# A change to a kernel

A Trainium2 kernel in raw Bass. Each change is traced through the code before it is run; then its result is given, and at the end why.

## The inputs

From the reference program:

~~~python
D_MODEL = 1024
BATCH = 1
SEQ = 512
DEPTH = 2
GRID_W = 64
CTX_LEN = 256
Q_BLOCK = 128
EPS = 1e-6
ROPE_BASE = 10000.0
H_A = 8
Q_LORA = 384
KV_LORA = 256
NOPE_A = 64
ROPE_A = 32
V_A = 64
H_B = 4
DH_B = 64
V_B = 2 * DH_B
D_FF = 2816
CONV_W = 3
QKV_B = H_B * 2 * DH_B
IN_W = Q_LORA + KV_LORA + ROPE_A + 3 * QKV_B + 2 * D_MODEL
A_HEADS = 8
HEAD_DIM = 64
A_WIDTH = A_HEADS * HEAD_DIM
IDX_HEADS = 4
IDX_DIM = 64
TOPK_MAX = 256
ATTN_SCALE = HEAD_DIM ** -0.5
IDX_SCALE = (IDX_DIM ** -0.5) * (IDX_HEADS ** -0.5)
ROPE_THETA = 500000.0
ROT_DIM = HEAD_DIM // 4
B_HEADS = 4
B_DK = 32
B_DV = 64
B_KWIDTH = B_HEADS * B_DK
B_VWIDTH = B_HEADS * B_DV
GATE_RANK = 16
GATE_TAU = 16.0
CHUNK = 64
POOL_WINDOWS = (2, 4, 8, 16)
C_GROUPS = 4
C_GROUP_DIM = 64
C_WIDTH = C_GROUPS * C_GROUP_DIM
MIX_WIDTH = A_WIDTH + B_VWIDTH + C_WIDTH
IN_WIDTH = sum(SPLIT_SIZES)
CONV_WIDTH = 3
_drawn_inputs = setup_inputs
def setup_inputs(seed=0):
    out = dict(first_inputs(seed))
    for name, value in second_inputs(seed + 1).items():
        if name != "x":
            out[name + "_2"] = value
    return out
def setup_inputs(seed=0):
    import zlib
    import numpy as np
    out = dict(_drawn_inputs(seed))
    spreads = {}
    factors = {'g_mix': 5.568,
     'g_ffn': 3.047,
     'g_q': 8.0,
     'g_kv': 8.0,
     'lam_q1': 4.593,
     'lam_k1': 4.801,
     'lam_q2': 4.577,
     'lam_k2': 5.167,
     'g_sub': 4.843,
     'conv_b': 4.653,
     'b_gate_2': 8.0,
     'gla_norm_g_2': 5.886,
     'norm2_g_2': 2.749,
     'conv_b_2': 6.677,
     'final_norm_g_2': 2.842}
    for name, (base, spread) in spreads.items():
        noise = np.random.default_rng([zlib.crc32(name.encode()), seed]).standard_normal(out[name].shape)
        drawn = base * np.exp(spread * noise) if base else spread * noise
        out[name] = __import__('jax').numpy.asarray(drawn.astype(out[name].dtype))
    for name, factor in factors.items():
        out[name] = (out[name] * factor).astype(out[name].dtype)
    return out
~~~

## The kernel

This version passes the check below. Parts that the changes do not touch are left out, as marked.

~~~python
import math
import numpy as np
import concourse.bass as bass
import concourse.mybir as mybir
from concourse.alu_op_type import AluOpType as ALU
P = 128
D = 1024
DC = D // P
CTX, SEQ = 256, 512
TOK = CTX + SEQ
LAYERS = 2
EPS = 1e-6
# ... lines 13 to 21 left out
HEADS, HD = 8, 64
IDX_HEADS = 4
TOPK = min(256, SEQ // 4)
IDX_SCALE = (HD ** -0.5) * (IDX_HEADS ** -0.5)
ROPE_THETA, ROT = 500000.0, 16
GLA_HEADS, DK, DV = 4, 32, 64
# ... lines 28 to 31 left out
QT = SEQ // P
# ... lines 33 to 92 left out
    return sum(len(range(slot, len(tiles), slots)) for tiles, slots in zip(ADA_GROUPS[1:group], ADA_SLOTS[1:])
               if slot < slots)
class Count:
    def __init__(self, n=0):
        self.n, self.i, self.per = n, None, 0
    def add(self, k=1):
        self.n += k
        return self
    def now(self, back=0, times=1):
        v = (self.n - back) * times
        return v if self.i is None else self.i * (self.per * times) + v
# ... lines 104 to 123 left out
LAT = [(CTX, SEQ)]
def roped(tiles):
    events, pending = [], None
    for name, groups, rope in tiles:
        events += [("gemm", name, g) for g in groups]
        if pending is not None:
            events.append(("rot", pending, None))
        pending = name if rope else None
    if pending is not None:
# ... lines 133 to 148 left out
    after = {("qr", 0): ("dq", 3), ("qr", 1): ("qr", 0), ("qn", 0): ("qr", 1)}
# ... lines 150 to 185 left out
            at += 1
        slots[at].append(piece)
        done += w
    return [slots[2 * i:2 * i + 2] for i in range(len(steps))]
def key_fills(l):
    units = []
    for m in range(H_B):
        units += tile_of(("dk", m), BOTH)
        if m:
            units.insert(len(units) - 1, ("rot", ("dk", m - 1), None))
    return laid_out(units + [("rot", ("dk", H_B - 1), None)], l, True)
def gate_fills(l):
    return laid_out([e for m in range(DC) for e in tile_of(("ga", m), groups_of(l))], l, False)
def closes_slab(name, g):
    kind, m = name
    if kind in ("qr", "qn"):
        return g == LAT[0] and Q_TILES.index(name) % 2 == 1
    return g == LAT[0] and (kind != "kn" or m == H_A // 2 - 1)
def indexed(t):
    return [("idx", (t, h), None) for h in range(IDX_HEADS)]
def plain(*names):
    return [("gemm", name, g) for name in names for g in LAT]
GATE_ROW, KEY_ROW = 32, 64
IN2_INDEX = (plain(("qi", 0), ("qi", 1), "kgw") + [("rot", ("qi", 0), None), ("rot", ("qi", 1), None)]
             + plain(("uc", 0)) + [("rot", "ki", None), ("turn", "wi", None)])
IN2_PLAIN = (plain(("uc", 1)) + indexed(1) + plain("qb") + indexed(2) + plain("kb") + indexed(3)
             + plain(("rb", 0), ("rb", 1)) + [("gate", "z", None)])
# ... lines 213 to 219 stand in the diff
IN2_AT = [LAYERS * (MIX_SLABS + OUT_SLABS) + BOTH_SLABS + FFN_SLABS + l * (IN2_SLABS + OUT_SLABS + FFN_SLABS)
          for l in range(LAYERS)]
POOL_SLABS = [range(n + 5, n + 20) for n in IN2_AT]
OUT2_AT = [n + IN2_SLABS for n in IN2_AT]
FFN2_AT = [n + OUT_SLABS for n in OUT2_AT]
DOWN1_AT = IN2_AT[0] - 3 * DC
OUT1_AT = [MIX_SLABS, 2 * MIX_SLABS + OUT_SLABS + BOTH_SLABS]
DOWN2_AT = [n + 2 * FC for n in FFN2_AT]
SPARE = {2: 114, OUT1_AT[0] + OUT_SLABS + 1: 84, MIX_SLABS + OUT_SLABS + BOTH_SLABS + 1: 116, OUT1_AT[1] + OUT_SLABS + 1: 104,
         OUT2_AT[0] + 2: 24, OUT2_AT[1] + 2: 24}
def place_of(n):
    return (n - sum(e < n for e in SPARE)) % SPLIT_SLOTS
def slab_before(n):
    return max(k for k in range(n - SPLIT_SLOTS - 1, n) if k not in SPARE and place_of(k) == place_of(n))
def passes_over(n, passed):
    if n - SPLIT_SLOTS - 1 in SPARE and n not in passed:
        passed.add(n)
        return True
    return False
def build(nc, wstream, ada_w, c_in, params, x_in, rope_tab, pos_in, cnt_in, ada_first, c_cols, out):
    from contextlib import ExitStack
    ctx = ExitStack()
    with ctx:
        top = [16512]
        def sb(name, shape, dt=F32, at=None):
            n = 4 * int(np.prod(shape[1:]))
            n = -(-n // 32) * 32
            if at is None:
# ... lines 248 to 347 left out
        va = ph("va", 48, [P, QT, 512])
# ... lines 349 to 381 left out
        mix = ph("mix", 0, [P, DC, SEQ])
# ... lines 383 to 385 left out
        pT2 = [ph(f"pT2{i}", 114 + 4 * i, [P, 2, SEQ]) for i in range(2)]
        top8 = ph("top8", 108, [P, 8])
        mix_hl = [ph(f"mix_hl{k}", a, [P, 2, SEQ], F32R) for k, a in enumerate((78, 82, 122, 126, 56, 66, 62, 74))]
        ps = ctx.enter_context(nc.psum_tensor("ps", [P, 8, BANK], F32))
# ... lines 390 to 404 left out
        def sem(name):
            return ctx.enter_context(nc.semaphore(name))
# ... lines 407 to 419 left out
        rows_ready = sem("rows_ready")
        mods_ready = sem("mods_ready")
        mod_ready = sem("mod_ready")
        v_lam = sem("v_lam")
        acc_taken = sem("acc_taken")
        sq_ready = sem("sq_ready")
        sq_summed = sem("sq_summed")
        sums_ready = sem("sums_ready")
        var_ready = sem("var_ready")
        root_ready = sem("root_ready")
        rstd_ready = sem("rstd_ready")
        rstd_spread = sem("rstd_spread")
        full_ready = sem("full_ready")
        hi_ready = sem("hi_ready")
        hl_ready = sem("hl_ready")
        v_step = sem("v_step")
        a_step = sem("a_step")
        x_loaded = sem("x_loaded")
        x_first = sem("x_first")
        rot_done = sem("rot_done")
        rope_in = sem("rope_in")
        far_ready = sem("far_ready")
        conv_done = sem("conv_done")
        silu_done = sem("silu_done")
        merge_done = sem("merge_done")
        gate_ready = sem("gate_ready")
        s_ready = sem("s_ready")
# ... lines 447 to 452 stand in the diff
        o_taken = sem("o_taken")
        gate_ln = sem("gate_ln")
        lev_d = sem("lev_d")
        lev_e = sem("lev_e")
        qk_ready = sem("qk_ready")
        att_ready = sem("att_ready")
        att_off = sem("att_off")
        att_masked = sem("att_masked")
        ang_ready = sem("ang_ready")
        trig_ready = sem("trig_ready")
        idx_ready = sem("idx_ready")
        relu_ready = sem("relu_ready")
        score_step = sem("score_step")
        pool_ready = sem("pool_ready")
        g_step = sem("g_step")
        stored = sem("stored")
        final_ready = sem("final_ready")
        part_ready = sem("part_ready")
        raised_spread = sem("raised_spread")
        rs_ready = sem("rs_ready")
        tab_made = sem("tab_made")
        gl_scaled = sem("gl_scaled")
        qk_scaled = sem("qk_scaled")
        rb_scaled = sem("rb_scaled")
        search_on = sem("search_on")
        pooled = {}
        block = ctx.enter_context(nc.Block())
# ... lines 480 to 560 left out
        def _(pe):
            slab, res, sq, hl = Count(), Count(), Count(), Count()
            items, outs, norms, added = Count(), Count(), Count(), Count()
# ... lines 564 to 568 left out
            def open_acc(n, bank=None):
                res.add()
                if bank is not None:
# ... lines 572 to 575 left out
                if res.n > ACC_BANKS or res.i is not None:
# ... lines 577 to 595 left out
            def norm(segs, sums, heads=1):
                tiles = norm_sums(segs, sums, heads)
                norm_spread(0, tiles, heads)
            def norm_sums(segs, sums, heads=1):
# ... lines 600 to 602 left out
                weight = col("ones") if heads == 1 else col("headsum", 0, P)[:, 0:P:DV]
                tiles = [[c0 + t * P for c0, n in groups for t in range(n // P)] for _, groups in segs]
                count, at = sum(map(len, tiles)), 0
                for j, ((K, _), columns) in enumerate(zip(segs, tiles)):
# ... lines 607 to 612 left out
                    for c in columns:
                        o = ps[:, NORM_BANK, at * heads:(at + 1) * heads]
# ... lines 615 to 618 left out
            def norm_spread(first, count, heads=1, signal=rstd_spread):
                pe.wait_ge(rstd_ready, norms.now())
                for t in range(count):
                    j = first + t
                    for h in range(heads):
                        n = P // heads
                        mm = nc.tensor.matmul(ps[h * n:(h + 1) * n, ACC_BANKS + t // QT, (t % QT) * P:(t % QT + 1) * P],
                                              rstd[:, j * heads + h:j * heads + h + 1].to_broadcast([P, n]),
                                              col("ident", 0, P), start=True, stop=True)
                mm.then_inc(signal, 1)
            def wait_hl(n):
                hl.add(n)
                pe.wait_ge(hl_ready, hl.now())
# ... lines 632 to 642 left out
                pe.wait_ge(c_ready, 1)
                pe.wait_ge(block_loaded[b], 16)
                for k in range(DC):
                    r = slice(C_ROWS * (k % 4), C_ROWS * (k % 4) + C_ROWS)
                    mm = nc.tensor.matmul(ps[r, FIRST_BANKS[b], :], ada_c[0][:, k, :], first_w[b][:, k, :], start=k < 4,
                                          stop=k >= 4, tile_position=(0, r.start))
                mm.then_inc(block_summed, 1)
            def pick(b):
                picked.add()
                pe.wait_ge(rows_ready, picked.now())
                for q in range(FIRST_COLS // P):
                    mm = nc.tensor.matmul(ps[:, FIRST_BANKS[b], 2 * q:2 * q + 2], first_rows[b][:, q * P:(q + 1) * P],
                                          col("pick", 0, 2), start=True, stop=True)
                mm.then_inc(mods_ready, 1)
            picked = Count()
            def first_two(groups, act, beside=()):
                ws = [open_slab() for _ in groups]
                accs = [[open_acc(g[1]) for g in gs] for gs in groups]
                for k in range(DC):
                    if 1 <= k <= len(beside):
                        beside[k - 1]()
                    wait_hl(1)
                    for w, os, gs in zip(ws, accs, groups):
                        for o, g in zip(os, gs):
                            mm = product(o, w, k, act(k, g), k == 0, k == DC - 1)
                            if k == DC - 1:
                                mm.then_inc(slab_used if g == gs[-1] else acc_ready, 1)
# ... lines 670 to 675 stand in the diff
                        if s == 0:
# ... lines 677 to 684 stand in the diff
                            wait_hl(1)
                        for o, g in zip(accs[s], groups):
                            mm = product(o, ws[s], order[n], act(order[n], g), False, n == DC - 1)
                            if n == DC - 1:
                                mm.then_inc(slab_used if g == groups[-1] else part_ready, 1)
            def project(events, weight, act, perm, src, fresh=False, norm_step=None, layer=None, at=None,
                        beside=()):
                at, w = dict(at or {}), None
                if fresh:
                    names = [events[0][1], next(n for _, n, _ in events if n != events[0][1])]
                    first = [[g for kind, n, g in events if kind == "gemm" and n == name] for name in names]
                    before = res.n
                    first_two(first, act(names[0]), beside)
                    at = {names[0]: before + len(first[0]), names[1]: res.n}
                    events = events[sum(map(len, first)):]
                for kind, name, g in events:
                    if kind == "gemm":
                        t0, K, opens, closes, last = weight(name)
                        if opens and (name not in at):
                            w = open_slab()
                        gemm(w, t0, K, act(name), g, closes and g == last)
                        at[name] = res.n
                    elif kind == "idx":
                        index_logits(*name)
                    elif kind == "norm":
                        norm_step(name)
                    elif kind == "turn":
# ... lines 712 to 718 left out
                    elif kind == "gate":
# ... lines 720 to 730 left out
            placed = {}
            def mla(l):
                beside = ()
                if l == 0:
# ... lines 735 to 738 left out
                    norm_spread(0, tiles)
# ... lines 740 to 746 left out
                def step(what):
                    if what == "sums":
                        placed["tiles"] = norm_sums([(3, own_tokens(l, G)), (2, BOTH)], sumL[l])
                    elif what == "spread":
                        norm_spread(0, placed["tiles"])
# ... lines 752 to 755 left out
                def weight(name):
                    kind, m = name
                    if kind in ("qr", "qn"):
                        i = Q_TILES.index(name)
                        return 3 * (i % 2), 3, i % 2 == 0, i % 2 == 1, LAT[0]
                    if kind == "kn":
                        return 2 * m, 2, m == 0, m == H_A // 2 - 1, LAT[0]
                    return 0, DC, True, True, LAT[0]
# ... lines 764 to 799 left out
            def attend2(l, two, scores, values, fills):
# ... lines 801 to 812 left out
                def value(i):
                    pe.wait_ge(t_taken, items.now() + maps * (i + 1))
                    if outs.n + i:
                        pe.wait_ge(o_taken, outs.now() + i)
                    values(steps[i], i % 2, 6).then_inc(o_ready, 1)
# ... lines 818 to 842 left out
                outs.add(n)
# ... lines 844 to 956 left out
            def mixed(l):
# ... lines 958 to 982 left out
                for g in G:
                    o = open_acc(g[1])
                    for k in range(DC):
# ... lines 986 to 988 left out
                        elif g == G[-1] and k >= DC - H_B:
# ... lines 990 to 997 left out
                norm_spread(0, tiles // 2)
# ... lines 999 to 1002 left out
                norm_spread(tiles // 2, tiles // 2)
# ... lines 1004 to 1013 left out
                two_products(G, from_first(m_hl[l], l))
# ... lines 1015 to 1030 left out
            def chunk_norm(groups, sums, first=0, busy=True):
# ... lines 1032 to 1036 left out
                norm_spread(0, len(tiles))
                keep_busy(3 if busy else 0)
            def raised_products(two):
                sq.add(2 * DC if two else DC)
                for n in range(3):
                    w, o = open_slab(), open_acc(SEQ)
                    for k in range(DC):
                        if n == 0 and k == 0:
                            wait_hl(DC - 1)
                        elif n == 0 and k == DC - 1:
                            wait_hl(1)
                        elif n == 1 and k == 1:
                            chunk_sums(sumR[0], range(QT), 2 * DC - 3 if two else DC - 1)
                        elif n == 1 and k == 4 and two:
                            chunk_sums(sumR[1], range(QT), 1, QT)
                        elif n == 2 and k == 0:
                            norm_spread(0, 2 * QT if two else QT, signal=raised_spread)
                        mm = product(o, w, k, own(h2)(k, (0, SEQ)), k == 0, k == DC - 1)
                    mm.then_inc(slab_used, 1)
            def ffn(n, raised=False):
# ... lines 1057 to 1059 left out
                else:
                    chunk_norm(LAT, sumN[0], CTX)
# ... lines 1062 to 1078 left out
            def wait_gated(k, chunks):
                if k == 0:
                    wait_hl(chunks - 2)
                elif k >= chunks - 2:
# ... lines 1083 to 1086 left out
            def ffn_both():
                chunk_norm(BOTH, sumN[0])
                for half in range(2):
# ... lines 1090 to 1097 left out
                    for m in range(DC):
                        os = [open_acc(g[1]) for g in BOTH]
                        for k in range(HALF):
# ... lines 1101 to 1105 left out
                            for o, g in zip(os, BOTH):
# ... lines 1107 to 1109 left out
                                elif k == HALF - 1:
# ... lines 1111 to 1115 left out
            def in2(l):
                src = {"qa": qa, "ka": ka, "qi": qi}
                def projections(events, at=None):
                    project(events, lambda name: (0, DC, True, True, LAT[-1]), lambda name: own(h2),
# ... lines 1120 to 1139 left out
            def gla(l):
# ... lines 1141 to 1146 left out
                def products(p):
                    heads = [2 * p, 2 * p + 1]
# ... lines 1149 to 1152 left out
                    for bank, c, lev, j, q0, nq in ((0, P, 0, 0, 2 * P, 2 * P), (1, 0, 0, 1, 2 * P, 2 * P),
                                                    (0, 0, 1, 0, P, P), (0, 3 * P, 1, 2, 3 * P, P)):
                        for h in heads:
                            block_product(h, bank, c, lev, j * P, P, q0, nq)
                    for lev in (4, 2, 3):
                        half = HALVES[lev]
                        for j in range(QT):
                            for k0 in (0,) if lev != 3 else (0, 2 * half):
                                for h in heads:
# ... lines 1162 to 1174 left out
            def gla_values(p):
# ... lines 1176 to 1183 left out
                            nc.tensor.matmul(o[:, (j + 1) * P:SEQ], v, att_off_t[h][:, at:at + (QT - 1 - j) * P],
                                             start=False, stop=False)
                mm.then_inc(o_ready, 1)
            def dsa(l):
                wait_rot()
                n = len(STEPS_2)
                pe.wait_ge(att_off, pairs.now())
                pe.wait_ge(att_masked, pairs.now())
                def scores(i):
                    j, t = STEPS_2[i]
                    if i >= 2:
                        pe.wait_ge(s_max, maps.now() + 2 * (i - 1))
                    for a in range(2):
                        r = slice(HD * a, HD * a + HD)
                        mm = nc.tensor.matmul(ps[:, 2 * (i % 2) + a, 0:(t + 1) * P], qa[r, j, t * P:(t + 1) * P],
                                              ka[r, j, 0:(t + 1) * P], start=True, stop=True)
                    mm.then_inc(s_ready, 1)
                def turn_maps(i):
                    j, t = STEPS_2[i]
                    pe.wait_ge(p_normed, normed.now() + i + 1)
                    if i:
                        pe.wait_ge(t_taken, items.now() + i)
                    for a in range(2):
                        for k in range(t + 1):
                            mm = nc.tensor.transpose(ps[:, 4 + a, k * P:(k + 1) * P], p2[i % 3][:, a, k * P:(k + 1) * P],
                                                     col("ident", 0, P))
                    mm.then_inc(t_ready, 1)
# ... lines 1211 to 1223 stand in the diff
                    gla_values(p)
                outs.add(2)
# ... lines 1226 to 1250 stand in the diff
                if l == 0:
                    lambdas()
                mla(l)
                attn_a(l)
                token_major(h_hl, [t * P for t in range(TOK // P)], 512, 4)
                attn_b(l)
                maps.add(4 * len(steps_of(l)))
                mixed(l)
                ffn_both() if l == 0 else ffn(SEQ)
            for l in range(LAYERS):
                in2(l)
                gla(l)
                dsa(l)
                mixed2(l)
                ffn(SEQ, raised=True)
            chunk_norm(LAT, sumR[0], CTX, busy=False)
        @block.scalar
        def _(act):
            res, acc, slab, sq, full = Count(), Count(), Count(), Count(), Count()
            norms, squared, rots, items, outs = (Count() for _ in range(5))
            merges, steps, idx, spreads = (Count() for _ in range(4))
            cut, passed = Count(), set()
            copy = ACT.Copy
            def take(n, closes, bank=None):
                res.add()
                if closes:
# ... lines 1277 to 1281 left out
                return ps[:, (res.n - 1) % ACC_BANKS if bank is None else bank, 0:n]
            def bring(dst, src, func=copy, closes=False, **kw):
# ... lines 1284 to 1286 left out
            def split_high():
# ... lines 1288 to 1296 left out
                nc.scalar.activation(split_of(n)[:, 0, :], raw[:, n % RAW_SLOTS, :], copy).then_inc(hi_split, 1)
# ... lines 1298 to 1316 left out
            def roots(n, first=0):
                norms.add()
                act.wait_ge(var_ready, norms.now())
                r = rstd[:, first:first + n]
                nc.scalar.activation(r, r, ACT.Sqrt).then_inc(root_ready, 1)
# ... lines 1322 to 1331 left out
            def raise_chunk(m, gains, double=False):
# ... lines 1333 to 1335 left out
                if gains is not None and not double:
                    nc.scalar.activation(h2[:, 0, m, :], xm, ACT.Identity, scale=gains(m)).then_inc(hi_ready, 1)
                for i in range(2 if double else 1):
# ... lines 1339 to 1344 left out
                    if double and i == 0:
                        step(nc.scalar.activation(xm, xm, ACT.Identity, scale=col("g_final", m)))
                        nc.scalar.activation(h2[:, 0, m, :], xm, ACT.Identity, scale=gains(m)).then_inc(hi_ready, 1)
            def take_spread(*dsts):
                spreads.add()
                act.wait_ge(raised_spread, spreads.now())
                for i, dst in enumerate(dsts):
                    ins = nc.scalar.activation(dst[:, :], ps[:, ACC_BANKS + i, :], copy)
                ins.then_inc(rs_ready, 1)
            def highs(chunks, src, dst, groups, shift=None):
                for k in range(chunks):
                    full.add()
                    act.wait_ge(full_ready, full.now())
                    for g in groups:
                        c = slice(g[0], g[0] + g[1])
                        if shift is None:
                            ins = nc.scalar.activation(dst(k)[:, c], src(k)[:, c], copy)
                        else:
                            ins = nc.scalar.activation(dst(k)[:, c], src(k)[:, c], ACT.Identity, bias=shift(k, g))
                    ins.then_inc(hi_ready, 1)
# ... lines 1365 to 1370 left out
            def block_rows(b):
                summed.add()
                act.wait_ge(block_summed, summed.now())
                nc.scalar.activation(first_rows[b][:, :], ps[:, FIRST_BANKS[b], :], copy).then_inc(rows_ready, 1)
# ... lines 1375 to 1377 left out
            def settle(l, kind, name, g, bank=None):
                first = TOK - SEQS[l]
                if kind == "rot":
# ... lines 1381 to 1385 left out
                    elif k >= 2:
                        act.wait_ge(rot_done, k - 1)
                    bring(rot[l][rot_place(l, name, k)][:, :], o)
                else:
# ... lines 1390 to 1395 left out
                    elif kind in ("ckv", "kn", "dk"):
# ... lines 1397 to 1403 left out
            def mla(l):
# ... lines 1405 to 1412 left out
                roots(TOK // P)
# ... lines 1414 to 1426 left out
                for n, (kind, name, g) in enumerate(lora_events(l)):
# ... lines 1428 to 1431 left out
                    elif name == "squares":
                        squares(lambda k: cq[l][:, k, :], 3, [(0, SEQS[l])], sumL[l][0], sqL[l])
                        squares(lambda k: ckv[l][:, k, :], 2, BOTH, sumL[l][1], sqL[l])
                    elif name == "sums":
                        roots((SEQS[l] + TOK) // P)
# ... lines 1437 to 1444 left out
            def attend2(l, two, fills):
# ... lines 1446 to 1455 left out
                def taken(i, a):
                    nk = steps[i][2]
                    act.wait_ge(t_ready, items.now() + maps * i + a + 1)
                    if i >= 2:
                        act.wait_ge(o_ready, outs.now() + i - 1)
                    if l == 0:
                        d, o = (pT[l][i % 2][a] if two else pT_b[i % 2])[:, 0:nk], banks(4, nk)
                    elif i % 2:
# ... lines 1464 to 1466 left out
                    nc.scalar.activation(d, o, copy).then_inc(t_taken, 1)
# ... lines 1468 to 1485 left out
                outs.add(len(steps))
            maxed = Count()
            def attn_a(l):
                attend2(l, True, key_fills(l))
                act.wait_ge(o_taken, outs.now())
                act.wait_ge(rot_done, rots.now())
                for k in range(4):
                    nc.scalar.activation(oA_hl[l][0][k][:, :], qn[l][:, k, :], copy).then_inc(hi_ready, 1)
# ... lines 1494 to 1500 left out
            def token_major(n, width, slabs, dst, scale=None):
                for _ in range(slabs - 1):
                    pass_slab()
                for t in range(n):
                    o, last = take(width, t == n - 1, bank=t if n > ACC_BANKS else None), t == n - 1
                    if scale is None:
# ... lines 1507 to 1509 left out
            def mixed(l):
# ... lines 1511 to 1513 left out
                act.wait_ge(o_taken, outs.now())
# ... lines 1515 to 1533 left out
                roots(H_B * SEQS[l] // P)
# ... lines 1535 to 1560 left out
            def merged_high(l, k):
                act.wait_ge(merge_done, merges.now() + k + 1)
                nc.scalar.activation(m_hl[l][:, 0, k, :], ga[l][:, k, :], copy).then_inc(hi_ready, 1)
            def which(g):
                return slice(0, 1) if g[0] == CTX else slice(1, 2)
            def ffn(l, n):
                roots(n // P)
# ... lines 1568 to 1579 left out
            def gated(m, n):
# ... lines 1581 to 1583 left out
                nc.scalar.activation(g_hl[:, 0, m, 0:n], cb[:, 0:n], copy).then_inc(hi_ready, 1)
            def ffn2(l):
                for m in range(FC):
# ... lines 1587 to 1589 left out
                    if m == 0:
                        roots(QT)
# ... lines 1592 to 1613 left out
            def ffn_both(l):
                roots(TOK // P)
                split_high()
                highs(DC, lambda k: unN[k % 2], lambda k: h2w[:, 0, k, :], BOTH, lambda k, g: mod[:, l, 3 * DC + k, which(g)])
                def tile(m, j):
# ... lines 1619 to 1628 left out
                    nc.scalar.activation(gw_hl[:, 0, m, :], cbw[:, :], copy).then_inc(hi_ready, 1)
# ... lines 1630 to 1653 left out
            def in2(l):
# ... lines 1655 to 1659 left out
                def gemm(name):
                    o = take(SEQ, True)
                    if name == "kgw":
                        nc.scalar.activation(ki[KEY_ROW:P, :], o[KEY_ROW:P, :], copy)
                        nc.scalar.activation(ki[0:P - KEY_ROW, :], o[KEY_ROW:P, :], copy)
                        nc.scalar.activation(wi_rows[0:IDX_HEADS, :], o[0:IDX_HEADS, :], copy, scale=IDX_SCALE)
                        r = slice(GATE_ROW, GATE_ROW + GATE_RANK)
                        bring(wi_rows[r, :], o[r, :], closes=True)
                    elif isinstance(name, str):
                        bring(whole[name][:, :], o, closes=True)
                    elif name[0] == "uc":
                        bring(uc[:, name[1], PAD:], o, closes=True)
                    elif name[0] == "qa":
                        bring(qa[:, name[1], :], o, closes=True, scale=-HD ** -0.5)
                    else:
                        bring(dsts[name[0]][:, name[1], :], o, closes=True)
                def projections(events, j, beside=None):
                    for kind, name, g in events:
                        if kind == "idx":
                            index_relu(*name)
                        elif kind == "gemm":
                            gemm(name)
                        elif kind == "turn":
# ... lines 1683 to 1686 left out
                        elif kind == "gate":
                            bring(z, take(SEQ, False), ACT.Identity, bias=col(f"b_gate{l}"))
                        else:
# ... lines 1690 to 1695 left out
                            if beside is not None:
# ... lines 1697 to 1699 left out
                roots(QT)
                if l == 0:
                    roots(QT, QT)
# ... lines 1703 to 1713 left out
                token_major(QT, 512, 1, lambda t: va[:, t, :], inv)
# ... lines 1715 to 1729 left out
                nc.scalar.activation(relu[t % 2][h][:, 0:nk], ps[:, ACC_BANKS + h, 0:nk], ACT.Relu).then_inc(relu_ready, 1)
            pairs, levels = Count(), Count()
            def mix_high(k):
                nc.scalar.activation(mix_hl[k][:, 0, :], mix[:, k, :], copy).then_inc(hi_ready, 1)
            def gla(l):
                for c in range(2):
                    bring(mix[:, 6 + c, :], take(SEQ, False), ACT.Identity, scale=col(f"pool_scale{l}", c))
                act.wait_ge(acc_taken, res.now())
                act.wait_ge(qk_ready, (l + 1) * 10)
                for k in (6, 7):
                    mix_high(k)
                split_high()
                for p in range(2):
                    pairs.add()
                    act.wait_ge(att_ready, pairs.now())
                    for h in range(2):
                        ins = nc.scalar.activation(att_off_t[2 * p + h][:, :], banks(3 * h, 6 * P), copy)
                    ins.then_inc(att_off, 1)
                act.wait_ge(rb_scaled, l + 1)
                nc.scalar.activation(rb[:, :, :], rb[:, :, :], ACT.Silu).then_inc(silu_done, 1)
            def dsa(l):
                n = len(STEPS_2)
                def exps(i):
                    nk, st = (STEPS_2[i][1] + 1) * P, stat[:, i % 2, :]
                    for a in range(2):
                        act.wait_ge(s_max, maxed.now() + 2 * i + a + 1)
                        p = p2[i % 3][:, a, 0:nk]
# ... lines 1757 to 1764 stand in the diff
                    outs.add()
                    act.wait_ge(o_taken, outs.now())
                    squares(lambda _: mix[:, 4 + p, :], 1, [(0, SEQ)], sumG[p], None)
                for i in range(n):
                    nk = (STEPS_2[i][1] + 1) * P
                    if i + 2 < n and longest(i):
                        exps(i + 2)
                    act.wait_ge(t_ready, items.now() + i + 1)
# ... lines 1773 to 1786 stand in the diff
                    act.wait_ge(full_ready, full.now())
                    mix_high(k)
                for m in range(DC):
                    pass_slab()
                    raise_chunk(m, lambda m: col(f"norm2{l}", m))
            for l in range(LAYERS):
                if l == 0:
                    silu_c(0)
                    lambdas()
                mla(l)
                attn_a(l)
                attn_b(l)
                mixed(l)
                ffn_both(l) if l == 0 else ffn(l, SEQ)
            for l in range(LAYERS):
                in2(l)
                gla(l)
                dsa(l)
                mixed2(l)
                ffn2(l)
            roots(QT)
        @block.vector
        def _(dve):
            res, vs, sqs, norms, his, added, ada = (Count() for _ in range(7))
            outs, silus, merges = Count(), Count(), Count()
            idx, pairs, levels, measured, tables = Count(), Count(), Count(), Count(), Count()
# ... lines 1813 to 1843 left out
            def inverse(segs, sums, ring, heads=1):
                add_squares(segs, sums, ring)
                reciprocal_roots(segs, heads)
                wait_spread()
            def add_squares(segs, sums, ring):
                for j, (K, groups, _) in enumerate(segs):
# ... lines 1850 to 1858 left out
            def reciprocal_roots(segs, heads=1):
                reciprocal_of(segs, heads)
                refined_roots(segs, heads)
            def reciprocal_of(segs, heads=1):
# ... lines 1863 to 1865 left out
                for _, groups, n_feat in segs:
                    tiles = sum(n for _, n in groups) // P
                    n = tiles * heads
# ... lines 1869 to 1872 left out
            def refined_roots(segs, heads=1):
                at = sum(n for _, groups, _ in segs for _, n in groups) // P * heads
                r, t = rstd[:, 0:at], newton[:, 0:at]
                dve.wait_ge(root_ready, norms.now())
                v(nc.vector.tensor_tensor(t, r, r, ALU.mult))
                v(nc.vector.tensor_tensor(t, t, ms[:, 0:at], ALU.mult))
                v(nc.vector.tensor_scalar(t, t, -0.5, 1.5, ALU.mult, ALU.add))
                nc.vector.tensor_tensor(r, r, t, ALU.mult).then_inc(rstd_ready, 1)
# ... lines 1881 to 1886 left out
            def low(src, dst, shift=None):
                dve.wait_ge(hi_ready, his.add().now())
                if shift is None:
                    ins = nc.vector.tensor_tensor(dst[1], src, dst[0].bitcast(F32), ALU.subtract)
                else:
                    for c, value in shift:
                        ins = nc.vector.scalar_tensor_tensor(dst[1][:, c], src[:, c], value, dst[0][:, c].bitcast(F32),
                                                             ALU.add, ALU.subtract)
                ins.then_inc(hl_ready, 1)
            def norm(segs, sums, ring, un):
                inverse([seg[0:3] for seg in segs], sums, ring)
                scale_rows(segs, un)
            def scale_rows(segs, un):
                at, j, last = 0, 0, None
                for K, groups, _, src, gains, shift, dst in segs:
                    c = span(groups)
                    for k in range(K):
                        u = un[j % 2]
                        if his.n:
                            dve.wait_ge(hl_ready, his.now())
# ... lines 1907 to 1912 left out
                        if last is not None:
                            low(*last)
                        shifts = None if shift is None else [
# ... lines 1916 to 1919 left out
                low(*last)
# ... lines 1921 to 1933 left out
            def raised_low(m, gains, sums):
                if gains is not None:
                    dve.wait_ge(hi_ready, his.add().now())
                    nc.vector.scalar_tensor_tensor(h2[:, 1, m, :], x[:, m, CTX:TOK], gains(m), h2[:, 0, m, :].bitcast(F32),
                                                   ALU.mult, ALU.subtract).then_inc(hl_ready, 1)
# ... lines 1939 to 1996 left out
            def free_place():
                dve.wait_ge(hl_ready, his.now())
# ... lines 1999 to 2040 left out
            def turn(l, name):
# ... lines 2042 to 2046 left out
                elif kind == "qr":
                    dst, tab = qr[l][:, m, SEQS[l] - SEQ:], ropeA[l]
                elif kind == "dq":
# ... lines 2050 to 2054 left out
            def settle(l, kind, name, g):
# ... lines 2056 to 2058 left out
                elif closes_slab(name, g):
                    split_low()
            def mla(l):
# ... lines 2062 to 2080 left out
                segs = lora_segments(l)
                brief = [seg[0:3] for seg in segs]
                for kind, name, g in lora_events(l):
                    if kind != "norm":
                        settle(l, kind, name, g)
                    elif name == "squares":
                        add_squares(brief, sumL[l], sqL[l])
                    elif name == "sums":
                        reciprocal_roots(brief)
                    else:
                        wait_spread()
                        scale_rows(segs, unL[l])
# ... lines 2093 to 2104 left out
            def attend2(l, normalise, output, fills, far=False):
# ... lines 2106 to 2112 left out
                def out_tile(i):
                    dve.wait_ge(o_ready, outs.now() + i + 1)
                    output(steps[i], 6).then_inc(o_taken, 1)
# ... lines 2116 to 2123 left out
                for i in range(len(steps)):
# ... lines 2125 to 2130 left out
                    if i >= 1:
                        fill(i - 1)
                        out_tile(i - 1)
                fill(len(steps) - 1)
                out_tile(len(steps) - 1)
                scored.add(len(steps))
                exped.add(2 * len(steps))
                outs.add(len(steps))
            def attn_a(l):
# ... lines 2140 to 2150 left out
                for k in range(4):
                    if k == 3:
                        dve.wait_ge(hl_ready, his.now())
                    low(qn[l][:, k, :], (oA_hl[l][0][k][:, :], oA_hl[l][1][k][:, :]))
# ... lines 2155 to 2169 left out
            def mixed(l):
# ... lines 2171 to 2194 left out
                def merged_low(k):
                    dve.wait_ge(merge_done, merges.now() + merged.now())
                    low(ga[l][:, k, :], (m_hl[l][:, 0, k, :], m_hl[l][:, 1, k, :]))
# ... lines 2198 to 2258 left out
            def gated(m, other):
# ... lines 2260 to 2263 left out
                low(cb[:, 0:n], [g_hl[:, p, m, 0:n] for p in range(2)])
# ... lines 2265 to 2269 left out
            def take_residual(m, g, gate, slab):
                res.add()
                if slab is None:
# ... lines 2273 to 2276 left out
                if gate is None:
# ... lines 2278 to 2301 left out
            def down(first, l, gains, sums, turns):
                for m in range(DC):
                    split_low(2)
                    take_residual(m, LAT[0], None if l is None else mod[:, l, 5 * DC + m, 0:1], first + 3 * m + 2)
# ... lines 2306 to 2310 left out
            def ffn_both(l):
# ... lines 2312 to 2314 left out
                def tile(m, j, chunk):
# ... lines 2316 to 2326 left out
                    low(cbw[:, :], [gw_hl[:, p, chunk, :] for p in range(2)])
# ... lines 2328 to 2389 left out
            def in2(l):
                dsts = {"qa": qa, "ka": ka, "qi": qi}
                def results(events, j, beside=None):
                    for kind, name, g in events:
# ... lines 2394 to 2398 left out
                        elif kind == "rot":
# ... lines 2400 to 2402 left out
                            if beside is not None:
# ... lines 2404 to 2495 left out
            def mix_low(k):
                low(mix[:, k, :], (mix_hl[k][:, 0, :], mix_hl[k][:, 1, :]))
            def gla(l):
                res.add(2)
                for k in (6, 7):
                    mix_low(k)
                causal = col("gla_mask", 0, P).unsqueeze(1).to_broadcast([P, QT, P])
                blocks = lambda t: t.rearrange("p (j i) -> p j i", i=P)
                dve.wait_ge(rot_done, rots.now())
                for p in range(2):
                    pairs.add()
                    dve.wait_ge(att_ready, pairs.now())
                    for h in range(2):
                        ins = nc.vector.tensor_tensor(blocks(att_diag[2 * p + h][:, :]), blocks(ps[:, 3 * h + 2, :]), causal,
                                                      ALU.mult)
                    ins.then_inc(att_masked, 1)
            def dsa(l):
                n = len(STEPS_2)
                segs = [(1, [(0, SEQ)], DV)] * 2
                def maxima(i):
                    t = STEPS_2[i][1]
                    nk, st = (t + 1) * P, stat[:, i % 2, :]
                    dve.wait_ge(s_ready, scored.now() + i + 1)
                    for a in range(2):
                        nc.vector.tensor_tensor_reduce(out=p2[i % 3][:, a, 0:nk], in0=ps[:, 2 * (i % 2) + a, 0:nk],
                                                       in1=far[:, t, 0:nk], scale=1.0, scalar=-TAKEN, op0=ALU.add,
                                                       op1=ALU.min, accum_out=st[:, a:a + 1]).then_inc(s_max, 1)
                def normalise(i):
                    nk, st = (STEPS_2[i][1] + 1) * P, stat[:, i % 2, :]
                    dve.wait_ge(p_ready, exped.now() + 2 * (i + 1))
                    v(nc.vector.reciprocal(st[:, 4:6], st[:, 2:4]))
                    for a in range(2):
# ... lines 2528 to 2537 stand in the diff
                for p in range(2):
                    outs.add()
                    dve.wait_ge(o_ready, outs.now())
                    nc.vector.tensor_copy(mix[:, 4 + p, :], ps[:, 6 + p, :]).then_inc(o_taken, 1)
                for i in range(n):
# ... lines 2543 to 2562 stand in the diff
                wait_spread()
                for k in range(2):
                    v(nc.vector.scalar_tensor_tensor(unG[k][:, :], mix[:, 4 + k, :], col(f"gla_g{l}", k),
                                                     spread(ACC_BANKS, k * QT, SEQ), ALU.mult, ALU.mult))
                    nc.vector.tensor_tensor(mix[:, 4 + k, :], unG[k][:, :], rb[:, k, :], ALU.mult).then_inc(full_ready, 1)
                for k in (4, 5):
                    mix_low(k)
                for m in range(DC):
                    take_residual(m, LAT[0], None, OUT2_AT[l] + m)
                    split_low()
                    raised_low(m, lambda m: col(f"norm2{l}", m), 1)
            for l in range(LAYERS):
                if l == 0:
                    start()
                mla(l)
                attn_a(l)
                attn_b(l)
                mixed(l)
                ffn_both(l) if l == 0 else ffn(l, SEQ)
            for l in range(LAYERS):
                in2(l)
                gla(l)
                dsa(l)
                mixed2(l)
                ffn2(l)
            last_norm()
        @block.gpsimd
# ... lines 2590 to 2673 left out
def constants():
# ... lines 2675 to 2679 left out
    c["perm_2"] = swap_matrix(ROT, ROT // 2, HD)
# ... lines 2681 to 2687 left out
    for b in range(0, P, HD):
# ... lines 2689 to 2725 left out
def weight_stream(a):
# ... lines 2727 to 2796 left out
    for l in range(LAYERS):
# ... lines 2798 to 2803 left out
        parts[:, span(KEY_ROW, HD)] = w[:, span(1792, HD)]
# ... lines 2805 to 2850 left out
~~~

## The check

Each version is built for the chip and then run in the instruction-level simulator with its race detector on. The run must end, and the outputs must be finite and agree with the reference within bounds. A version can fail by a data race, a semaphore race, a deadlock, NaN or inf, wrong values, a read of memory that it has not written, or a refusal by the build. The simulator fills memory that was never written with NaN and refuses most reads of bytes that still belong to an earlier tile.

## Change 1, to the kernel above

~~~diff
--- before.py
+++ after.py
@@ -213,7 +213,7 @@
 IN2_ROPED = roped([((name, m), LAT, True) for name in ("qa", "ka") for m in range(HEADS * HD // P)])
 INDEX_ROTS, IN2_ROTS = 3, 3 + 2 * HEADS * HD // P
 STEPS_2 = [(j, t) for j in range(HEADS // 2) for t in range(QT)]
-NORM_STEP = len(STEPS_2) - 3
+NORM_STEP = 2
 def longest(i):
     return STEPS_2[i][1] == QT - 1
 MIX_ORDER = (6, 7, 0, 1, 2, 3, 4, 5)
@@ -447,6 +447,7 @@
         s_max = sem("s_max")
         p_ready = sem("p_ready")
         p_normed = sem("p_normed")
+        pair_ready = sem("pair_ready")
         t_ready = sem("t_ready")
         t_taken = sem("t_taken")
         o_ready = sem("o_ready")
@@ -670,6 +671,8 @@
             def two_products(groups, act, order=range(DC), between=None):
                 ws, accs, early = [], [], DC - 2
                 for s in range(2):
+                    if s and between is not None:
+                        between()
                     ws.append(open_slab())
                     accs.append([open_acc(g[1]) for g in groups])
                     for n in range(early):
@@ -677,8 +680,6 @@
                             wait_hl(1)
                         for o, g in zip(accs[s], groups):
                             product(o, ws[s], order[n], act(order[n], g), n == 0, False)
-                if between is not None:
-                    between()
                 for s in range(2):
                     for n in range(early, DC):
                         if s == 0:
@@ -1211,13 +1212,18 @@
                 def value(i):
                     j, t = STEPS_2[i]
                     pe.wait_ge(t_taken, items.now() + i + 1)
-                    pe.wait_ge(o_taken, outs.now() + max(i - 1, 0))
+                    if t == 0 and j < 2:
+                        pe.wait_ge(o_taken, outs.now() - 1 + j)
+                    elif t == 0:
+                        pe.wait_ge(hl_ready, hl.now() + 2 + j - 1)
                     for k in range(t + 1):
                         for a in range(2):
                             h = 2 * j + a
-                            mm = nc.tensor.matmul(ps[HD * a:HD * a + HD, 6 + i % 2, 0:P], va[:, k, h * HD:(h + 1) * HD],
-                                                  pT2[i % 2][:, a, k * P:(k + 1) * P], start=k == 0, stop=k == t)
-                    mm.then_inc(o_ready, 1)
+                            mm = nc.tensor.matmul(ps[HD * a:HD * a + HD, 6 + j % 2, t * P:(t + 1) * P],
+                                                  va[:, k, h * HD:(h + 1) * HD], pT2[i % 2][:, a, k * P:(k + 1) * P],
+                                                  start=k == 0, stop=k == t)
+                    if longest(i):
+                        mm.then_inc(pair_ready, 1)
                 scores(0)
                 scores(1)
                 for p in range(2):
@@ -1226,25 +1232,22 @@
                 for i in range(n):
                     if i + 2 < n:
                         scores(i + 2)
-                    if i == NORM_STEP + 1:
+                    if STEPS_2[i - 1] == (1, 0):
                         pe.wait_ge(var_ready, norms.now())
                     if i:
                         value(i - 1)
                     if i == NORM_STEP:
-                        pe.wait_ge(o_taken, outs.now() + i - 1)
+                        pe.wait_ge(o_taken, outs.now())
                         placed["tiles"] = norm_sums([(1, [(0, SEQ)])] * 2, sumG, heads=2)
                     turn_maps(i)
                 value(n - 1)
                 items.add(n)
                 normed.add(n)
                 exped.add(2 * n)
-                outs.add(n)
                 maps.add(2 * n)
             def mixed2(l):
-                norm_spread(0, placed["tiles"], heads=2)
-                pe.wait_ge(o_taken, outs.now())
                 act = lambda k, g: (mix_hl[k][:, 0, :], mix_hl[k][:, 1, :])
-                two_products(LAT, act, MIX_ORDER)
+                two_products(LAT, act, MIX_ORDER, lambda: norm_spread(0, placed["tiles"], heads=2))
                 for _ in range(2, DC):
                     gemm(open_slab(), 0, DC, act, (0, SEQ), True)
             for l in range(LAYERS):
@@ -1757,8 +1760,8 @@
                         nc.scalar.activation(p, p, ACT.Exp, bias=st[:, a:a + 1], scale=-1.0,
                                              accum_out=st[:, 2 + a:3 + a]).then_inc(p_ready, 1)
                 def high(j):
-                    act.wait_ge(o_taken, outs.now() + QT * (j + 1))
-                    mix_high(j)
+                    act.wait_ge(pair_ready, HEADS // 2 * l + j + 1)
+                    nc.scalar.activation(mix_hl[j][:, 0, :], ps[:, 6 + j % 2, :], copy).then_inc(hi_ready, 1)
                 exps(0)
                 exps(1)
                 for p in range(2):
@@ -1773,14 +1776,12 @@
                     nc.scalar.activation(pT2[i % 2][:, :, 0:nk], ps[:, 4:6, 0:nk], copy).then_inc(t_taken, 1)
                     if i + 2 < n and not longest(i):
                         exps(i + 2)
-                    if i == NORM_STEP:
-                        roots(2 * 2 * QT)
                     if i and i % QT == 0:
                         high(i // QT - 1)
                 high(n // QT - 1)
+                roots(2 * 2 * QT)
                 items.add(n)
                 maxed.add(2 * n)
-                outs.add(n)
             def mixed2(l):
                 for k in (4, 5):
                     full.add()
@@ -2528,10 +2529,8 @@
                         p = p2[i % 3][:, a, 0:nk]
                         ins = nc.vector.tensor_scalar(p, p, st[:, 4 + a:5 + a], None, ALU.mult)
                     ins.then_inc(p_normed, 1)
-                def out_tile(i):
-                    j, t = STEPS_2[i]
-                    dve.wait_ge(o_ready, outs.now() + i + 1)
-                    nc.vector.tensor_copy(mix[:, j, t * P:(t + 1) * P], ps[:, 6 + i % 2, 0:P]).then_inc(o_taken, 1)
+                def rest(j):
+                    low(ps[:, 6 + j % 2, :], (mix_hl[j][:, 0, :], mix_hl[j][:, 1, :]))
                 maxima(0)
                 maxima(1)
                 split_low()
@@ -2543,20 +2542,15 @@
                     normalise(i)
                     if i + 2 < n:
                         maxima(i + 2)
-                    if i:
-                        out_tile(i - 1)
-                        if i % QT == 1 and i > 1:
-                            mix_low(i // QT - 1)
+                    if i > 1 and i % QT == 1:
+                        rest(i // QT - 1)
                     if i == NORM_STEP:
                         add_squares(segs, sumG, None)
                         reciprocal_of(segs, heads=2)
-                    elif i == NORM_STEP + 1:
-                        refined_roots(segs, heads=2)
-                out_tile(n - 1)
-                mix_low(n // QT - 1)
+                rest(n // QT - 1)
+                refined_roots(segs, heads=2)
                 scored.add(n)
                 exped.add(2 * n)
-                outs.add(n)
             def mixed2(l):
                 silus.add()
                 dve.wait_ge(silu_done, silus.now())
~~~

### Trace

1. Hunks in order.
- a. `NORM_STEP` goes from 13 to 2.
- b. New semaphore `pair_ready`.
- c, d. `between()` moves ahead of the second slab's early products in `two_products`.
- e. PE `value`: new waits on `o_taken` and `hl_ready`; output goes to bank `6 + j % 2`, columns `t*P`; `o_ready` is replaced by `pair_ready` at t = 3.
- f. PE loop: the `var_ready` wait moves to i = 5; the `o_taken` wait at `NORM_STEP` changes; `outs.add(n)` goes; `norm_spread` becomes `between`; the `o_taken` wait in `mixed2` goes.
- g. ACT `high(j)` copies `ps[:, 6 + j % 2, :]` to `mix_hl[j][:, 0, :]` after `pair_ready`.
- h. ACT `roots` moves after the loop; `outs.add(n)` goes.
- i. DVE `out_tile` is replaced by `rest(j)`, a `low` out of PSUM.
- j. DVE calls `rest` at i = 5, 9, 13 and at the end; `refined_roots` moves to the end; `outs.add(n)` goes.

2. Counts. QT = 4, n = 16, step i = 4j + t. All three engines drop `outs.add(n)`, and `o_ready` and `o_taken` each lose 16 increments a layer, so they agree. `pair_ready` rises 4 a layer; ACT waits for `4*l + j + 1`: 1..4, then 5..8. These match.

3. Accumulation in one bank. The groups t = 0..3 now share bank 6 or 7 at disjoint columns. The Trainium skill, PSUM — Partial Sum Buffer, states that a start matmul clears the written-bits of the whole bank on the quadrants it writes, and leaves the data. Group t ends at k = t before group t + 1 starts, and a = 0 and a = 1 use partitions 0–63 and 64–127. No open group loses its bits, and all 512 columns are written before `pair_ready`.

4. First use of banks 6 and 7. With O the count before the GLA outputs, `outs.now()` is O + 2 in the loop. j = 0 waits for O + 1, the copy of bank 6; j = 1 waits for O + 2, the copy of bank 7. Both are closed by `.then_inc(o_taken, 1)` on those copies.

5. Reuse of banks 6 and 7. Let H be PE's `hl.now()` in `dsa`. DVE's `gla` raises `hl_ready` to H + 2 with `mix_low(6)` and `mix_low(7)`, which PE counts only in `mixed2`. `rest(0..3)` give H + 3..H + 6. j = 2 waits for H + 3, `rest(0)` on bank 6; j = 3 waits for H + 4, `rest(1)` on bank 7. Each `rest` waited on `hi_ready` from `high`, so ACT's read is covered too. `MIX_ORDER` 6, 7, 0, 1, 2, 3, 4, 5 still matches the increments.

6. Cycles in the loop. `value(8)` runs at PE i = 9 and needs `rest(0)` at DVE i = 5. That needs `high(0)` at ACT i = 4, which needs `value(3)` at PE i = 4, which needs `t_taken` from ACT i = 3. DVE i = 5 also needs `scores(7)`, issued at PE i = 5 before the `var_ready` wait. `var_ready` comes at DVE i = 2 after PE's `norm_sums` at i = 2. Every link points backwards. At i = 0, `STEPS_2[-1]` is (3, 3), so that wait does not fire.

7. `NORM_BANK` against the attention banks. Its definition is left out. The new wait sits just before `value(4)`, the first write to bank 7, which fits `NORM_BANK` = 7. In that case `norm_sums` follows `o_taken >= O + 2`, and `value(4)` follows `var_ready`, which DVE raises in `reciprocal_of`, whose body is left out. `value(0..3)` write bank 6 only. The printed waits order this use.

8. Operands. `high` is an ACT copy from PSUM into an F32R SBUF tile. `low` has one PSUM input and one SBUF input, which is within the limit of one PSUM tensor input. ACT and DVE read the same bank, ordered by `dve.wait_ge(hi_ready, his.add().now())`. `mix[:, 0:4]` is no longer written, and its only printed readers, `mix_high(j)` and `mix_low(j)` for j < 4, are gone.

9. SBUF aliases of `mix_hl[0..3]`, at offsets 78, 82, 122, 126. `high(j)` is issued at the same place, ACT i = 4(j + 1). Its old wait implied `value(4j + 3)` done; `pair_ready` says the same. `rest` stands where `mix_low` stood. The earlier owners of these offsets are left out.

10. Late roots. ACT `roots` follows `high(3)` and waits on `var_ready`, raised long before. DVE `refined_roots` follows `rest(3)` and waits on `root_ready`. `rstd`, `ms` and `newton` have no other printed user in between. `rstd_ready` arrives without needing anything from PE's `mixed2`.

11. The moved `norm_spread(0, 8, heads=2)`. It writes banks `ACC_BANKS + t // QT` for t = 0..7, so `ACC_BANKS` and `ACC_BANKS + 1`. `ACC_BANKS` is left out, but `index_relu` uses `ACC_BANKS + h` for four heads, so it is at most 4. With 4 these are banks 4 and 5, last read by ACT's `pT2` copy at i = 15. `value(15)` waits for `t_taken` at items + 16, and the spread waits for `rstd_ready`, which follows `roots`, issued after that copy. The write comes after the read.

12. Does the spread meet an open accumulator? It now runs while `accs[0]` is open. `take` places results at `(res.n - 1) % ACC_BANKS`, below `ACC_BANKS`, so its start flag clears no bits of that group. Before it, PE needs H + 1..H + 6, all raised before `refined_roots`. DVE's `wait_spread` then releases `mix_low(4)` and `mix_low(5)`, which PE awaits only in the late loop. No cycle forms. Other printed callers pass no `between`.

13. Waits removed from the head of `mixed2`: `rstd_ready` and `o_taken`. The first products of slab 0 now write an accumulator bank 0..3 right after `value(15)`. Those banks held scores: step 14 in banks 0 and 1, step 15 in banks 2 and 3, read by DVE `maxima`. `turn_maps(15)` waits for `p_normed` + 16, raised by `normalise(15)`, which waited on `p_ready`; `exps(15)` waited on `s_max` for both maps. `exps(14)` did likewise for step 14, seen through `turn_maps(14)`. The reads finish before the overwrite.

14. Later users of banks 6 and 7. The last readers are `rest(2)` and `rest(3)`. PE waits for H + 6 at n = 5 of slab 0, so any later PE write to them is ordered behind both.

15. ACT `squares` of `mix[:, 4 + p]` precede ACT's loop, so PE's `norm_sums` at i = 2 finds them without waiting on loop work: they need only `o_taken`, raised before DVE's loop. `exps(0)` and `exps(1)` ahead of them need only `maxima(0)` and `maxima(1)`.

16. Weighing. No printed line gives a certain fault. The riskiest new access is `value` overwriting bank 6 at j = 2 after ACT and DVE read it; `pe.wait_ge(hl_ready, hl.now() + 2 + j - 1)` closes it. Next is bank 7 shared with the norm sums, held by the `var_ready` wait before `value(4)`. The left-out bank constants and `reciprocal_of` leave some risk of a race. The forecast is a pass.

Verdict before the run: it passes the check (chance of passing: 77 in 100).

### Result

The version passed the check. It also gave the right result on a Trainium2 chip.

## Why change 1 passed

A near version deadlocked:

~~~text
DeadlockException: Deadlock detected!
simulate(): machine quiescent with 17 timeline(s) still parked — deadlock:
  core 0 I-13340: parked on SemWait { wait: SyncWait { sync_type: semaphore, id: 154, ant_name: Some("t_taken"), wait_mode: sem_ge_imm, wait_value: Some(137), wait_reg: None }, receive_overhead_ns: 12 }
  core 0 I-18636: parked on SemWait { wait: SyncWait { sync_type: semaphore, id: 156, ant_name: Some("o_taken"), wait_mode: sem_ge_imm, wait_value: Some(87), wait_reg: None }, receive_overhead_ns: 4 }
[cut]
~~~

From that version to this one:

~~~diff
--- before.py
+++ after.py
@@ -448,4 +448,5 @@
         p_ready = sem("p_ready")
         p_normed = sem("p_normed")
+        pair_ready = sem("pair_ready")
         t_ready = sem("t_ready")
         t_taken = sem("t_taken")
@@ -1223,5 +1224,5 @@
                                                   start=k == 0, stop=k == t)
                     if longest(i):
-                        mm.then_inc(o_ready, 1)
+                        mm.then_inc(pair_ready, 1)
                 scores(0)
                 scores(1)
@@ -1244,5 +1245,4 @@
                 normed.add(n)
                 exped.add(2 * n)
-                outs.add(HEADS // 2)
                 maps.add(2 * n)
             def mixed2(l):
@@ -1761,5 +1761,5 @@
                                              accum_out=st[:, 2 + a:3 + a]).then_inc(p_ready, 1)
                 def high(j):
-                    act.wait_ge(o_ready, outs.now() + j + 1)
+                    act.wait_ge(pair_ready, HEADS // 2 * l + j + 1)
                     nc.scalar.activation(mix_hl[j][:, 0, :], ps[:, 6 + j % 2, :], copy).then_inc(hi_ready, 1)
                 exps(0)
@@ -1783,5 +1783,4 @@
                 items.add(n)
                 maxed.add(2 * n)
-                outs.add(HEADS // 2)
             def mixed2(l):
                 for k in (4, 5):
@@ -2553,5 +2552,4 @@
                 scored.add(n)
                 exped.add(2 * n)
-                outs.add(HEADS // 2)
             def mixed2(l):
                 silus.add()
~~~

The rule comes from the code: ACT's single `outs` counter sets its waits on both `o_ready` and `o_taken`, while in the printed lines PE's `outs` sets waits on `o_taken` and DVE's on `o_ready`; the three advance alike, so the two semaphores must rise equally. With `out_tile` gone, the `dsa` loop no longer raises `o_taken`; `rest` raises `hl_ready`. This version signals on `pair_ready`, awaited at `HEADS // 2 * l + j + 1`, and adds nothing to `outs` after the loop.

The near version kept `mm.then_inc(o_ready, 1)` and `outs.add(HEADS // 2)`. `o_ready` gained 4 a layer and `o_taken` did not, so every `o_taken` wait in the second `dsa` stood 4 too high.

The message names semaphores, not lines. I-18636, waiting for `o_taken` 87, is likely ACT's `act.wait_ge(o_taken, outs.now())` ahead of `squares`. If `outs` is 80 before the first `dsa` (inferred; the step lists are left out), the wait is 80 + 2 + 4 + 1 = 87, while the two GLA copies reach only 84. ACT then never makes the `pT2` copy, so I-13340, waiting for `t_taken` 137, is likely PE's `value(0)`.

In the kernel before the change the same wait held because `out_tile` raised `o_taken` once for each count of `outs.add(n)`.

Reuse of banks 6 and 7 is held by `pe.wait_ge(hl_ready, hl.now() + 2 + j - 1)`.

The trace in hindsight. Step 2 decided it: all three `outs.add(n)` go with 16 increments each of `o_ready` and `o_taken`, and the `pair_ready` waits run 1..4, then 5..8. Step 16 ranked bank reuse highest, while the near version broke on step 2's count.

Step 7 guessed `NORM_BANK` = 7 and relied on the unprinted `reciprocal_of`. Step 9 left the earlier owners of the `mix_hl` offsets open. Steps 11 and 13 took `ACC_BANKS` as 4. Step 15's "need only `o_taken`" rests on the unprinted body of `squares`. The clean run settles these doubts for the checker; the two constants themselves stay unconfirmed. The chip run separately gave the right result.

To carry over. In raw Bass, when one counter sets the wait values of two semaphores and a change removes or reroutes increments of one of them, recount both semaphores against the counter on every engine. Carry the count into the next layer, where a surplus can first become a wait that cannot be met.
